# A change to a kernel

A Trainium2 kernel in Tile for eight cores. Each change is traced through the code before it is run; then its result is given, and at the end why.

## The inputs

From the reference program:

~~~python
D_MODEL = 1024
BATCH = 1
SEQ = 512
DEPTH = 2
N_META = 16
ATT_BLOCK = 128
ATT_HEADS = 16
ATT_HEAD_DIM = 64
DN_HEADS = 8
DN_HEAD_DIM = 128
DN_CONV = 4
DN_CHUNK = 64
FFN_DIM = 2816
FFN_CONV = 3
N_ATTN_LAYERS = (DEPTH + 1) // 2
N_DN_LAYERS = DEPTH // 2
ATT_HD = ATT_HEADS * ATT_HEAD_DIM
DN_HD = DN_HEADS * DN_HEAD_DIM
ATT_IN = 4 * ATT_HD + ATT_HEADS
DN_IN = 4 * DN_HD + 2 * DN_HEADS
EPS = 1e-6
NEG = -1e30
kernel_name = "fox_gdn_hybrid_trunk"
_drawn_inputs = setup_float32
def setup_float32(seed: int = 0) -> dict:
    key = jax.random.key(0)
    ks = jax.random.split(key, 24)
    D = D_MODEL
    nrm = lambda k, shape, s: jax.random.normal(k, shape, jnp.float32) * s
    gain = lambda k, shape: 1.0 + 0.1 * jax.random.normal(k, shape, jnp.float32)
    dt = jnp.exp(jax.random.uniform(ks[12], (N_DN_LAYERS, DN_HEADS), jnp.float32,
                                    np.log(1e-3), np.log(1e-1)))
    return {
        "x": nrm(ks[0], (BATCH, SEQ, D), 1.0),
        "meta_tokens": nrm(ks[1], (N_META, D), 1.0),
        "norm_mix_pre": gain(ks[2], (DEPTH, D)),
        "norm_mix_post": gain(ks[3], (DEPTH, D)),
        "norm_ffn_pre": gain(ks[4], (DEPTH, D)),
        "norm_ffn_post": gain(ks[5], (DEPTH, D)),
        "attn_w_in": nrm(ks[6], (N_ATTN_LAYERS, D, ATT_IN), D ** -0.5),
        "attn_b_forget": jax.random.uniform(ks[7], (N_ATTN_LAYERS, ATT_HEADS), jnp.float32, 2.0, 6.0),
        "attn_q_norm": gain(ks[8], (N_ATTN_LAYERS, ATT_HEAD_DIM)),
        "attn_k_norm": gain(ks[9], (N_ATTN_LAYERS, ATT_HEAD_DIM)),
        "attn_w_out": nrm(ks[10], (N_ATTN_LAYERS, ATT_HD, D), ATT_HD ** -0.5),
        "dn_w_in": nrm(ks[11], (N_DN_LAYERS, D, DN_IN), D ** -0.5),
        "dn_conv": nrm(ks[13], (N_DN_LAYERS, DN_CONV, 3 * DN_HD), DN_CONV ** -0.5),
        "dn_a_log": jnp.log(jax.random.uniform(ks[14], (N_DN_LAYERS, DN_HEADS), jnp.float32, 1.0, 16.0)),
        "dn_dt_bias": dt + jnp.log(-jnp.expm1(-dt)),
        "dn_o_norm": gain(ks[15], (N_DN_LAYERS, DN_HEAD_DIM)),
        "dn_w_out": nrm(ks[16], (N_DN_LAYERS, DN_HD, D), DN_HD ** -0.5),
        "ffn_w_up": nrm(ks[17], (DEPTH, D, 2 * FFN_DIM), D ** -0.5),
        "ffn_conv": nrm(ks[18], (DEPTH, FFN_CONV, 2 * FFN_DIM), FFN_CONV ** -0.5),
        "ffn_w_down": nrm(ks[19], (DEPTH, FFN_DIM, D), FFN_DIM ** -0.5),
    }
def setup_float32(seed=0):
    import zlib
    import numpy as np
    out = dict(_drawn_inputs(seed))
    spreads = {}
    factors = {}
    for name, (base, spread) in spreads.items():
        noise = np.random.default_rng([zlib.crc32(name.encode()), seed]).standard_normal(out[name].shape)
        drawn = base * np.exp(spread * noise) if base else spread * noise
        out[name] = __import__('jax').numpy.asarray(drawn.astype(out[name].dtype))
    for name, factor in factors.items():
        out[name] = (out[name] * factor).astype(out[name].dtype)
    return out
def setup_inputs():
    return {k: jnp.asarray(v).astype(jnp.bfloat16) for k, v in setup_float32(0).items()}
~~~

## The kernel

This version passes the check below. Parts that the changes do not touch are left out, as marked.

~~~python
import contextlib
from concourse import bass, mybir
F32 = mybir.dt.float32
I32 = mybir.dt.int32
BF = mybir.dt.bfloat16
AF = mybir.ActivationFunctionType
OP = mybir.AluOpType
AX = mybir.AxisListType
G = [list(range(8))]
EPS = 1e-6
NEG = -1e30
RK, RA, RB = 1.59495378e9, -2.25330471, 2.28251846
DBG = None
REC = None
MANUAL = ("PE", "Activation", "DVE")
NWARM = 84
ORDER = """
x0 wm x0 co p1 x1 qkB1 wm*2 x0 wm*2 ga vB wm*2 x1 x0 qkA0 x1*2 wm*2 x1 wm prA0f x0 co vA wm qkB0 p1 qkA1 qkA0 in
qkA1 wm x1 atB1 vA*2 wm atA0 vB p1 wm qkB0 x0 qkA1 vB qkA0 wm pvB qkA1*2 qkA0 atB0 p1 in vA pvA qkB1 qkB0 qkA0 qkA1
qkB0 vB qkB1*2 re in qkB0 wm qkB1 vA*2 prB1m vA*2 vB qkB0 atB1 atB0 prB0m vB vA*2 ga prA0m wm*2 atB0 vB atB1 atA1 wm
vA atB0 qkA0 atA1*3 prA1f atB1 wm atA0 vB atB0*2 wm vB*2 atA0 atB1*2 atA0 scA wm ga vB ga*2 wm atB1 atB0 atB1 atB0
wm ga*2 vB qkB1 wm ga chB atB1 ga atB1 atA0 atB1 atB0 atA0 atB0*2 atA1*2 wm*2 atA0 wm pa atA0 atB0 wm upB0 atA1 atB0
wm*2 atA0*2 atB0 upA0 atB0 atA1 atA0 atA1 atB1 atA0 atB1 atA1 atB0 atA1 atA0 atB0 atB1 atA0 atA1 pvA atA1 atB0 re
atB0 pa atA1 pvA*2 atB1*2 atB0*2 atB1 wm atB1*2 pvA*3 atB1 pa atB1 atB0 atB1 co atB0 pvA atB1 pvA atB0 dnB1 pa atB1
pvB pvA pvB*3 prA0m pvB prA0m pa prA0m*2 re fiB prA0m pvB*2 prA0m*2 pvB prA0m pa pvB*2 re prA0m*2 re prA0m pvB
poA0m*2 prB0m poA0m prB0m poA0m*2 scB poA0m prB0m dnB0 prB0m dnA0 prB0m*3 poA0m prB0m pa prB0m poA0m*2 prB0m poA0m
prB0m poB0m prB1f poB0m wm poA0m co wm poB0m poA0m wm pa wm poB0m poA0m wm*2 pa poB0m poA0m pa poA0m poB0m poA0m
poB0m*2 chA wm poA0m poB0m poA0m wm upA0 poB0m upA0 poB0m*4 wm upA0 poB0m*3 upA0*4 prA1m upA0*3 poB0m frB wm co upA0
upB0 upA0*2 upB0*2 upA0 upB0 pa dnA0 co dnA0*8 co upB0*3 prB0f dnA0 upB0 co dnA0 prA0f*4 upB0 poA0f upB0 poA0f frA
poA0f*6 upB0*2 wm poA0f wm upB0 poA0f upB0 poA0f*5 upB0 poA0f pa dnB0*6 poA0f*2 frA dnB0*2 wm*2 in frA*2 dnB0 deA*2
dnB0 frA*3 dnB0 prB0f deA prB0f cvA1 prB0f*2 poB0f cvA1 poB0f*2 cvA1 deA poB0f*2 cvA1 poB0f deA chA poB0f*2 deA chA
wm chA poB0f wm frA chA cvA0 poB0f*2 frA upB1 chA cvA2 poB0f cvA0 poB0f chA poB0f*3 frA cvA2 frA wm fiA chA poB0f wm
chA wm cvA0 wm poB0f chA*2 frB*2 cvA2 deA cvA0 frB*2 deB*2 chA*2 deB chA deB chA deB frB chA deB chA frB deB chA frB
deB chA cvB1 cvA2 vqA chA deB cvB1 vqA pa deA wm cvB1 vqA*3 cvB1 chA deB*3 chB vqA chB*2 chA chB frB chA pa chA deB
upA1 chB cvB0 chA chB vqA chA cvB0 vqA chA scA cvB0 chB scA*3 chB scA*2 wm scA*2 chB frB chB cvB0 cvB2 scA cvB2 wm
scA chB*2 scA*2 wm chB scA deB chB*5 wm prA1m cvB2 vqB chB prA1m cvB2 prA1m chB vqB prA1m vqB*2 chB prA1m vqB*2
prA1m chB prA1m dnA1 prA1m*2 vqB prA1m*2 poA1m chB*2 poA1m*2 vqB wm chB*2 poA1m*3 scB wm*2 scB poA1m wm scB*2 poA1m
scB*2 poA1m scB*6 frB poA1m wm*2 poA1m scB poA1m wm scB wm*4 poA1m scB prB1m*3 poA1m prB1m*3 poA1m prB1m*2 poA1m wm
prB1m poA1m prB1m poA1m prB1m poB1m upA1 poB1m*4 upA1 wm poB1m*4 wm upA1 poB1m*2 upA1 poB1m upA1 poB1m upA1 poB1m*2
upA1 poB1m upA1*2 poB1m*2 upB1 upA1*3 upB1 wm upA1 dnA1*5 upB1*8 dnA1 upB1*3 dnA1 upB1 dnA1 dnB1*4 dnA1 dnB1*2 dnA1
dnB1 dnA1 dnB1 prA1f*4 dnB1 wm x1 frB wm poA1f*2 wm poA1f*2 wm dnB1 poA1f dnB1 prB1f*2 poA1f*3 prB1f*2 poB1f poA1f
fiA poB1f*2 wm*2 fiA poB1f wm*6 poB1f*5 wm fiB*2
"""
def input_shard_spec():
    return {}
class Sched:
    def __init__(self, nc):
        self.nc = nc
        self.tasks, self.events, self.pe, self.dve, self.now = {}, {}, 0.0, 0.0, 0.0
        self.log, self.cur = [], None
    def spawn(self, name, gen, rank=5, t=None):
        assert name not in self.tasks, name
        self.tasks[name] = [self.now if t is None else t, (rank, len(self.tasks)), gen, None, self.cur]
    def set(self, name, after=0.0):
        self.events[name] = self.now + after
        if REC is not None:
            REC["ev"][name] = self.cur
    def step(self, name):
        task = self.tasks[name]
        if task[2] is None or (task[3] is not None and task[3] not in self.events):
            return False
        if task[3] is not None:
            task[0] = max(task[0], self.events[task[3]])
        start = max(task[0], self.pe)
        self.now = task[0]
        self.cur = (name, sum(k == name for k, _ in self.log))
        n0 = len(self.nc.cur_bb.bb.instructions) if REC is not None else 0
        try:
            y = next(task[2])
        except StopIteration:
            y = None
        if REC is not None:
            REC["steps"].append((self.cur, task[3], task[4], [i.name for i in list(self.nc.cur_bb.bb.instructions)[n0:]]))
        self.log.append((name, y))
        task[3] = None
        if y is None:
            task[2] = None
        elif isinstance(y, str) or isinstance(y[0], str):
            task[3] = y
        else:
            pe, lat, dve = y if len(y) == 3 else (*y, 0.0)
            t = task[0]
            if pe:
                self.pe = t = start + pe
            if dve:
                self.dve = max(t, self.dve) + dve
            task[0] = (max(t, self.dve) if dve and lat else t) + lat
        return True
    def run(self, order):
        late = []
        for name in order:
            late.append(name)
            again = True
            while again:
                again = False
                for name in late:
                    if name in self.tasks and self.step(name):
                        late.remove(name)
                        again = True
                        break
# ... lines 101 to 114 left out
def pec(n, cols):
    return n * max(cols, 64) / 2300
class Half:
    def __init__(self, s, c0, L, C, blocks, b0):
        self.s, self.c0, self.L, self.C = s, c0, L, C
        self.n = L // 8
        self.blocks = blocks
        self.b0 = b0
        self.nc = -(-L // C)
        self.ct = [min(C, L - i * C) for i in range(self.nc)]
    def __repr__(self):
        return self.s
HA = Half("A", 0, 256, 128, [128, 128], 0)
HB = Half("B", 256, 272, 96, [96, 96, 80], 2)
HS = [HA, HB]
BS = [0, 128, 256, 352, 448, 528]
def kernel(tc, ins, outs):
# ... lines 132 to 134 left out
    V, P = nc.vector, nc.gpsimd
# ... lines 136 to 138 left out
        def _run(f, *a, **k):
            i = f(*a, **k)
            A_.last = A_.last[-5:] + [i]
            return i
        @staticmethod
        def activation(*a, **k):
            return A_._run(nc.scalar.activation, *a, **k)
        @staticmethod
        def copy(*a, **k):
            return A_._run(nc.scalar.copy, *a, **k)
        @staticmethod
        def mul(*a, **k):
            return A_._run(nc.scalar.mul, *a, **k)
    def dump(name, ap):
        if DBG is None:
            return
        d = nc.dram_tensor("dbg_" + name, list(ap.shape), ap.dtype)
        nc.sync.dma_start(out=d[:], in_=ap)
        DBG[name] = "dbg_" + name
    paced = []
    SYNC = mybir.DependencyInfo(mybir.DependencyClass.Sync, mybir.DependencyReason.DATA)
    held, hold = [], []
    def sync(out, in_):
        if hold:
            held.append(lambda: nc.sync.dma_start(out=out, in_=in_))
            return None
        return nc.sync.dma_start(out=out, in_=in_)
    def load(out, in_, depth=2):
        if hold:
            held.append(lambda: load(out, in_, depth))
            return None
        d = nc.sync.dma_start(out=out, in_=in_)
        if len(paced) >= depth:
            tc.add_manual_dep(d.ins, paced[-depth].ins.name, SYNC, reason="pace")
        paced.append(d)
        return d
    NOSYNC = mybir.DependencyInfo(mybir.DependencyClass.NoSync, mybir.DependencyReason.DATA)
    epoch = {"load": None, "users": []}
    SETS = {AF.Ln: ("natural_log_exp_and_others",), AF.Tanh: ("exp_and_others", "gelu_apprx_tanh_and_others"),
            AF.Exp: ("natural_log_exp_and_others", "exp_and_others"), AF.Gelu_apprx_tanh: ("gelu_apprx_tanh_and_others",)}
    def table(name):
        if epoch.get("name") == name:
            return
        i = nc.scalar.preload_act_table_set(name)
        for u in epoch["users"] + A_.last + ([epoch["load"]] if epoch["load"] is not None else []):
            tc.add_manual_dep(i.ins, u.ins.name, NOSYNC, reason="table")
        epoch["load"], epoch["users"], epoch["name"] = i, [], name
    def act(out, in_, func, **k):
        if epoch.get("name") not in SETS[func]:
            table(SETS[func][0])
        i = nc.scalar.activation(out, in_, func, **k)
        tc.add_manual_dep(i.ins, epoch["load"].ins.name, NOSYNC, reason="table")
        epoch["users"].append(i)
        return i
    with (
# ... lines 194 to 198 left out
    ):
        ep_c = tc.sbuf_pool(name="ep", bufs=1)
        ep = ep_c.__enter__()
        def ps(shape=None, dt=F32):
            return pp.tile(shape or [128, 512], dt, name="ps", tag="ps", bufs=8)
        def mm(o, l, r, s=True, e=True):
            return nc.tensor.matmul(o, l, r, start=s, stop=e)
        def tmp(shape, dt, name, tag=None, bufs=2):
            early = name[:2] in ("xn", "rq", "lf", "ch", "nc", "PT", "os", "mx", "mn") or name in ("sq", "rc")
            return (ep if early else sp).tile(shape, dt, name=name, tag=tag or name, bufs=bufs)
        x = ins["x"][0]
        meta = ins["meta_tokens"]
        xr = ep.tile([64, 1024], BF, name="xr")
        mt = ep.tile([16, 1024], BF, name="mt")
        w0 = wp.tile([128, 8, 516], BF, name="w0")
        win = ins["attn_w_in"][0].rearrange("(k p) c -> p k c", p=128)
        ident = cp.tile([128, 128], BF, name="ident")
        V.memset(ident[:], 1.0)
        P.affine_select(out=ident[:], in_=ident[:], pattern=[[-1, 128]], compare_op=OP.is_equal, fill=0.0, base=0, channel_multiplier=1)
        prm1 = cp.tile([16, 128], BF, name="prm1")
        prmq = cp.tile([2, 128], BF, name="prmq")
        prm2 = cp.tile([49, 128], BF, name="prm2")
        bfr = cp.tile([1, 2], BF, name="bfr")
        bf2 = cp.tile([1, 2], BF, name="bf2")
        fcr = cp.tile([12, 352], BF, name="fcr")
        dcr = cp.tile([4, 3, 128], BF, name="dcr")
# ... lines 225 to 229 left out
        for s in range(4):
            if s == 2:
                hold.append(1)
            load(w0[:, :, s * 128:(s + 1) * 128], win[:, :, bass.ds(pid * 128 + 1024 * s, 128)], 4)
            if s == 1:
                for j, n in enumerate(["attn_q_norm", "attn_k_norm"]):
                    nc.sync.dma_start(out=prmq[j:j + 1, :].rearrange("o (h d) -> o h d", h=2),
                                        in_=ins[n][0:1, :].unsqueeze(1).to_broadcast([1, 2, 64]))
                nc.sync.dma_start(out=bfr[:, 0:2], in_=ins["attn_b_forget"][0:1, bass.ds(pid * 2, 2)])
                nc.sync.dma_start(out=w0[:, :, 512:514], in_=win[:, :, bass.ds(pid * 2 + 4096, 2)])
        def load_params():
            for j, n in enumerate(["norm_mix_post", "norm_ffn_pre", "norm_ffn_post"]):
                sync(out=prm2[j * 16:j * 16 + 16, :], in_=ins[n].rearrange("l (k p) -> (l k) p", p=128))
            sync(out=prm2[48:49, :], in_=ins["dn_o_norm"][0:1, :])
            sync(out=bf2[:, 0:1], in_=ins["dn_a_log"][0:1, bass.ds(pid, 1)])
            sync(out=bf2[:, 1:2], in_=ins["dn_dt_bias"][0:1, bass.ds(pid, 1)])
            for l in range(2):
                for gu in range(2):
                    r = (l * 2 + gu) * 3
                    sync(out=fcr[r:r + 3, :], in_=ins["ffn_conv"][l][:, bass.ds(pid * 352 + gu * 2816, 352)])
            sync(out=dcr[:], in_=ins["dn_conv"][0].rearrange("t (s c) -> t s c", s=3)[:, :, bass.ds(pid * 128, 128)])
        def load_wo(l, src):
            t = wp.tile([128, 8, 1024], BF, name=f"wo{l}", tag="wo")
            src = src.rearrange("(k p) n -> p k n", p=128)
            for k in range(8):
                load(t[:, k], src[:, k])
            return t
        load_params()
        cat = nc.dram_tensor("cat", [128, 1024], BF)
        sync(out=cat[0:16, :], in_=meta[:, :])
        sync(out=cat[16:128, :].rearrange("(r a) c -> r a c", a=16), in_=x[0:224, :].rearrange("(r b a) c -> r b a c", b=2, a=16)[:, 1])
        xo = [ep.tile([H.n, 1024], BF, name=f"xo{H.s}") for H in HS]
# ... lines 262 to 265 left out
        def load_up(l):
            t = wp.tile([128, 8, 704], BF, name=f"up{l}")
            src = ins["ffn_w_up"][l].rearrange("(k p) c -> p k c", p=128)
            for k in range(0, 8, 2):
                for gu in range(2):
                    load(t[:, k:k + 2, gu * 352:gu * 352 + 352], src[:, k:k + 2, bass.ds(pid * 352 + gu * 2816, 352)])
            return t
        def load_down(l):
            t = wp.tile([128, 3, 1024], BF, name=f"down{l}")
            for m in range(3):
                n = 128 if m < 2 else 96
                load(t[0:n, m], ins["ffn_w_down"][l][bass.ds(pid * 352 + m * 128, n), :])
            return t
        up0 = load_up(0)
        dw0 = load_down(0)
        w1 = wp.tile([128, 8, 512], BF, name="w1")
        win1 = ins["dn_w_in"][0].rearrange("(k p) c -> p k c", p=128)
        wba = wp.tile([128, 8, 2], BF, name="wba")
# ... lines 284 to 290 left out
        blk64 = cp.tile([128, 128], BF, name="blk64")
        V.memset(blk64[:], 0.0)
        V.memset(blk64[0:64, 0:64], 1.0 / 64)
        V.memset(blk64[64:128, 64:128], 1.0 / 64)
        warm = cp.tile([128, 512], BF, name="warm")
        V.memset(warm[:], 0.0)
        onesD = cp.tile([128, 128], BF, name="onesD")
        V.memset(onesD[:], 1.0 / 1024)
        onerow = cp.tile([1, 128], BF, name="onerow")
        V.memset(onerow[:], 1.0)
        epsrow = cp.tile([1, 64], BF, name="epsrow")
        V.memset(epsrow[:], EPS)
        epsc = cp.tile([128, 2], F32, name="epsc")
        V.memset(epsc[:, 0:1], EPS)
        V.memset(epsc[:, 1:2], 1.0)
        eps = epsc[:, 0:1]
        one = epsc[:, 1:2]
        maskU = cp.tile([128, 128], BF, name="maskU")
        triw = cp.tile([128, 272], BF, name="triw")
        mall = cp.tile([34, 1], F32, name="mall")
        V.memset(maskU[:], 0.0)
        V.memset(triw[:], 1.0)
        V.memset(mall[:], 0.0)
        pc = cp.tile([128, 128], F32, name="pc")
        scb = cp.tile([128, 4], F32, name="scb")
        gq8 = cp.tile([128, 1], F32, name="gq8")
        gok = cp.tile([128, 1], F32, name="gok")
        ealog = cp.tile([128, 1], F32, name="ealog")
        fcc = cp.tile([128, 3, 12], F32, name="fcc")
        dcc = cp.tile([128, 12], F32, name="dcc")
        dgs = cp.tile([128, 12, 128], BF, name="dgs")
        def params1():
            t = ps([128, 64], BF)
            nc.tensor.transpose(t[:, 0:16], prm1[:], ident[0:16, 0:16])
            V.tensor_copy(pc[:, 0:16], t[:, 0:16])
            ev("pc")
            yield 0.1, 0
            t = ps([128, 64], BF)
            nc.tensor.transpose(t[:, 0:2], prmq[:], ident[0:2, 0:2])
            V.tensor_copy(pc[:, 65:67], t[:, 0:2])
            V.tensor_scalar(gq8[:], pc[:, 65:66], 0.125, None, OP.mult)
            ev("pq")
            yield 0.1, 0
            t = ps()
            mm(t[:, 0:2], onerow[:], bfr[:])
            V.tensor_copy(scb[:, 0:2], t[:, 0:2])
            ev("pb")
            yield 0.1, 0
        def params2():
            t = ps([128, 64], BF)
            nc.tensor.transpose(t[:, 0:49], prm2[:], ident[0:49, 0:49])
            V.tensor_copy(pc[:, 16:65], t[:, 0:49])
            V.tensor_scalar(gok[:], pc[:, 64:65], 0.5, None, OP.mult)
            t = ps()
            mm(t[:, 0:2], onerow[:], bf2[:])
            V.tensor_copy(scb[:, 2:4], t[:, 0:2])
            act(ealog[:], scb[:, 2:3], AF.Exp)
            t = ps([128, 3, 12], BF)
            for m in range(3):
                M = 128 if m < 2 else 96
                nc.tensor.transpose(t[0:M, m], fcr[:, m * 128:m * 128 + M], ident[0:12, 0:12])
            V.tensor_copy(fcc[:, 0:2], t[:, 0:2])
            V.tensor_copy(fcc[0:96, 2], t[0:96, 2])
            t = ps([128, 3, 4], BF)
            for s in range(3):
                nc.tensor.transpose(t[:, s], dcr[:, s], ident[0:4, 0:4])
            V.tensor_copy(dcc[:], t[:].rearrange("p s t -> p (s t)"))
        def rsqrt(dst, src, shape, nm):
            y = tmp(shape, F32, "rsy" + nm)
            q = tmp(shape, F32, "rsq" + nm)
            V.tensor_scalar(y[:].bitcast(I32), src.bitcast(I32), -0.5, RK, OP.mult, OP.add)
            yield 0, 0.12, 0.1
            V.tensor_tensor(q[:], y[:], y[:], OP.mult)
            yield 0, 0.12, 0.1
            V.tensor_tensor(q[:], q[:], src, OP.mult)
            yield 0, 0.12, 0.1
            h2 = tmp(shape, F32, "rsh" + nm)
            V.scalar_tensor_tensor(h2[:], q[:], RA, q[:], OP.add, OP.mult)
            yield 0, 0.12, 0.1
            V.scalar_tensor_tensor(dst, h2[:], RB, y[:], OP.add, OP.mult)
            yield 0, 0.12, 0.1
        wos, ups, dws = (wo0, wo1), (up0, up1), (dw0, dw1)
        aT = ep.tile([128, 8, 528], BF, name="aT")
        ms = ep.tile([128, 6], F32, name="ms")
        def gains(w):
            return pc[:, 0:8].unsqueeze(2).to_broadcast([128, 8, w])
        def t_x(i):
            n = 64 if i else 16
            src = xr if i else mt
            m = ms[0:n, 3 * i:3 * i + 1]
            m2 = ms[0:n, 3 * i + 1:3 * i + 3]
            sq = ep.tile([n, 1024], BF, name=f"xn{i}")
            A_.activation(sq[:, 0:512], src[:, 0:512], AF.Square, scale=1.0 / 32, accum_out=m2[:, 0:1])
            V.scalar_tensor_tensor(sq[:, 512:], src[:, 512:], 1.0 / 1024, src[:, 512:], OP.mult, OP.mult, accum_out=m2[:, 1:2])
            yield 0, 0
            V.tensor_tensor(m, m2[:, 0:1], m2[:, 1:2], OP.add)
            act(m, m, AF.Ln, bias=eps[0:n])
            act(m, m, AF.Exp, scale=-0.5)
            yield 0, 0
            d = ep.tile([n, n], BF, name=f"dg{i}")
            V.tensor_scalar(d[:], ident[0:n, 0:n], m, None, OP.mult)
            yield 0, 0
            t = ps([128, 8, 64])
            for k in range(8):
                mm(t[:, k, 0:n], src[:, k * 128:(k + 1) * 128], d[:])
            yield "pc"
            if i == 0:
                V.tensor_tensor(aT[:, :, 0:16], t[:, :, 0:16], gains(16), OP.mult)
                ev("meta")
                yield 0.1, 0
                return
            parts = []
            for H, c, w in ((HA, 0, 30), (HB, 30, 34)):
                a = ep.tile([128, 8, w], BF, name="xt" + H.s)
                made = V.tensor_tensor(a[:], t[:, :, c:c + w], gains(w), OP.mult)
                parts.append((H, a, w))
            yield 0.1, 0
            hold.clear()
            last = None
            for f in held:
                d = f()
                if last is None:
                    tc.add_manual_dep(d.ins, made.ins.name, SYNC, reason="pace")
                else:
                    tc.add_manual_dep(d.ins, last.ins.name, NOSYNC, reason="pace")
                last = d
            ev("ld")
            pairs = []
            for H, a, w in parts:
                c = 16 if H is HA else H.c0
                pairs.append((a[:], aT[:, :, c:c + 8 * w].rearrange("p k (r t) -> p k r t", t=w)))
            exchange(*pairs, repeat="R p k f -> S p k R f")
            ev(("x", HA))
            ev(("x", HB))
            yield 0, 0
        def t_warm():
            for _ in range(NWARM):
                mm(ps()[:], ident[:], warm[:])
                yield 0.26, 2.5
        qa = ep.tile([128, 2, 528], BF, name="qa")
        ka = ep.tile([128, 2, 528], BF, name="ka")
        P.memset(ka[96:128], 1.0)
        va = ep.tile([128, 5, 2, 65], BF, name="va")
        gate = ep.tile([128, 5, 128], BF, name="gate")
        zf = ep.tile([128, 5, 2], F32, name="zf")
        lfx = ep.tile([128, 5, 2, 34], BF, name="lfx")
        car = ep.tile([34, 1], F32, name="car")
        ogs = [ep.tile([128, 128], BF, name=f"og{b}") for b in range(5)]
        sch = Sched(nc)
        ev = sch.set
        def t_init():
            V.memset(qa[64:128], 1.0)
            yield 0, 0
            V.memset(ka[64:96], 0.0)
            yield 0, 0
            V.memset(va[:, :, :, 64:65], 2.0)
            V.memset(zf[:], 0.0)
            V.memset(lfx[:], 0.0)
            ev("init")
            yield 0, 0
        def t_qk(H, s):
            cs = slice(H.c0, H.c0 + H.L)
            yield "meta"
            yield ("x", H)
            p = ps()
            for k in range(8):
                mm(p[:, 0:H.L], w0[:, k, s * 128:(s + 1) * 128], aT[:, k, cs], k == 0, k == 7)
            sq = tmp([128, 272], BF, "sq")
            A_.activation(sq[:, 0:H.L], p[:, 0:H.L], AF.Square)
            yield pec(8, H.L), 0.45
            yield "pq"
            p2 = ps()
            mm(p2[:, 0:H.L], blk64[:], sq[:, 0:H.L])
            r = tmp([128, 272], F32, "rqk")
            act(r[:, 0:H.L], p2[:, 0:H.L], AF.Ln, bias=eps)
            act(r[:, 0:H.L], r[:, 0:H.L], AF.Exp, scale=-0.5)
            gc = gq8[:] if s == 0 else pc[:, 66:67]
            dst = qa if s == 0 else ka
            for hh in range(2):
                sl = slice(64 * hh, 64 * hh + 64)
                V.scalar_tensor_tensor(dst[0:64, hh, cs], p[sl, 0:H.L], gc[sl], r[sl, 0:H.L], OP.mult, OP.mult)
            yield pec(1, H.L), 2.0
            ev(("qk", H, s))
        def t_v(H):
            yield "meta"
            yield ("x", H)
            yield "ld"
            yield "pb"
            for j, nb in enumerate(H.blocks):
                b = H.b0 + j
                p = ps()
                for k in range(8):
                    mm(p[0:nb, 0:258], aT[:, k, BS[b]:BS[b] + nb], w0[:, k, 256:514], k == 0, k == 7)
                V.tensor_tensor(zf[0:nb, b], p[0:nb, 256:258], scb[0:nb, 0:2], OP.add)
                V.tensor_copy(va[0:nb, b, :, 0:64], p[0:nb, 0:128].rearrange("p (h d) -> p h d", h=2))
                A_.copy(ogs[b][0:nb], p[0:nb, 128:256])
                yield pec(8, 258), 0
            yield 0, 0.5
            bs = slice(H.b0, H.b0 + len(H.blocks))
            nb = len(H.blocks)
            lf = tmp([128, 3, 2], F32, "lf")
            A_.activation(lf[:, 0:nb], zf[:, bs], AF.Abs)
            act(lf[:, 0:nb], lf[:, 0:nb], AF.Exp, scale=-1.0)
            act(lf[:, 0:nb], lf[:, 0:nb], AF.Ln, bias=one)
            ev(("ln", H))
            V.scalar_tensor_tensor(lf[:, 0:nb], zf[:, bs], 0.0, lf[:, 0:nb], OP.min, OP.subtract)
            hi = tmp([128, 3, 2], BF, "lfh")
            V.tensor_copy(hi[:, 0:nb], lf[:, 0:nb])
            for d in range(2):
                V.tensor_copy(lfx[:, bs, 0, d:d + 33:32], lf[:, 0:nb])
            for d in range(2):
                V.tensor_tensor(lfx[:, bs, 1, d:d + 33:32], lf[:, 0:nb], hi[:, 0:nb], OP.subtract)
            yield 0, 2.2
            yield "c0"
            p = ps()
            for j, kb in enumerate(H.blocks):
                for e in range(2):
                    c = BS[H.b0 + j] - H.c0
                    mm(p[0:34, c:H.L], lfx[0:kb, H.b0 + j, e, :], triw[0:kb, 0:H.L - c], j == 0 and e == 0, j == nb - 1 and e == 1)
            c = p[0:34, 0:H.L]
            chi = tmp([34, 272], BF, "chi", bufs=1)
            ncf = tmp([34, 272], F32, "ncf", bufs=1)
            if H is HA:
                A_.activation(chi[:, 0:H.L], c, AF.Copy, scale=-1.0)
                V.tensor_scalar(ncf[:, 0:H.L], c, -1.0, None, OP.mult)
                V.tensor_copy(car[:], p[0:34, H.L - 1:H.L])
            else:
                V.tensor_scalar(ncf[:, 0:H.L], c, car[:], -1.0, OP.add, OP.mult)
                A_.copy(chi[:, 0:H.L], ncf[:, 0:H.L])
            for hh in range(2):
                r = slice(32 * hh, 32 * hh + 2)
                V.scalar_tensor_tensor(ka[64:66, hh, H.c0:H.c0 + H.L], chi[r, 0:H.L], mall[r], ncf[r, 0:H.L], OP.mult, OP.add)
            yield pec(4, 200), 1.6
            ev(("c", H))
        def t_gates():
            yield ("ln", HA)
            yield ("ln", HB)
            table("exp_and_others")
            for b in range(5):
                nb = BS[b + 1] - BS[b]
                act(gate[0:nb, b], ogs[b][0:nb], AF.Tanh, scale=0.5)
                V.tensor_scalar(gate[0:nb, b], gate[0:nb, b], 1.0, None, OP.add)
                yield 0, 0
            yield 0, 0
            ev("exp")
        def t_res():
            yield "ld"
            yield 0, 0
            for H, t in zip(HS, xo):
                p = ps([128, 8, 34], BF)
                for k in range(8):
                    nc.tensor.transpose(p[:, k, 0:H.n], t[:, k * 128:(k + 1) * 128], ident[0:H.n, 0:H.n])
                h = ap.tile([128, 8, H.n], F32, name=f"h0{H.s}", tag="h" + H.s, bufs=2)
                V.tensor_copy(h[:], p[:, :, 0:H.n])
                H.h = h
                yield pec(8, 64), 0
            ev("res")
        def t_params():
            yield "ld"
            yield 0, 0
            params2()
            yield 0.4, 0
            ev("params")
            yield from make_fdg(0)
            ev(("fdg", 0))
            for j in range(12):
                P.tensor_scalar(dgs[:, j], ident[:], dcc[:, j:j + 1], None, OP.mult)
                if j % 2:
                    yield 0, 0
            ev("dgs")
            yield from make_fdg(1)
            ev(("fdg", 1))
        def t_att(H, hh):
            c0, L, nb = H.c0, H.L, len(H.blocks)
            tg = f"{H.s}{hh}"
            mns = []
            mxps = []
            if H is HB:
                yield ("qk", HA, 1)
                yield ("qk", HB, 0)
                yield ("c", HA)
                for j, nq in enumerate(H.blocks):
                    b = H.b0 + j
                    mxp = tmp([128, 2], F32, "mxp" + tg, bufs=3)
                    s0 = ps()
                    mm(s0[0:nq, 0:256], qa[0:66, hh, BS[b]:BS[b] + nq], ka[0:66, hh, 0:256])
                    V.tensor_reduce(mxp[0:nq, 0:1], s0[0:nq, 0:256], AX.X, OP.max)
                    mxps.append(mxp)
                    yield pec(1, 256), 0, 0.35
            yield ("qk", H, 0)
            yield ("qk", H, 1)
            yield ("c", H)
            yield "exp"
            yield "c0"
            for j, nq in enumerate(H.blocks):
                b = H.b0 + j
                ql = qa[0:66, hh, BS[b]:BS[b] + nq]
                s1 = ps()
                d0 = BS[b] - c0
                if d0:
                    mm(s1[0:nq, 0:d0], ql, ka[0:66, hh, c0:c0 + d0])
                dg = s1[0:nq, d0:d0 + nq]
                mm(dg, ql, ka[0:66, hh, BS[b]:BS[b] + nq], True, False)
                mm(dg, ident[0:nq, 0:nq], maskU[0:nq, 0:nq], False, True)
                mn = tmp([128, 1], BF, "mn" + tg, bufs=3)
# ... lines 596 to 599 left out
                else:
                    V.tensor_reduce(mn[0:nq], s1[0:nq, 0:d0 + nq], AX.X, OP.max, negate=True)
                mns.append((mn, d0, nq))
                yield pec(2, d0 + nq), 0, 0.35
            yield 0, 0.3, 0.01
            pr = ps()
            for mn, d0, nq in mns:
                mm(pr[96:97, d0:d0 + nq], mn[0:nq], ident[0:nq, 0:nq])
            A_.copy(qa[96:97, hh, c0:c0 + L], pr[96:97, 0:L])
            yield pec(3, 64) + 0.1, 0.5
            if hh == 0:
                H.pt = ep.tile([128, 2 * (H.b0 + nb), 272], BF, name="pt" + H.s, tag="pt" + H.s)
# ... lines 612 to 615 left out
            for b in range(H.b0 + nb):
                kb = BS[b + 1] - BS[b]
                q0 = max(BS[b], c0)
                N = c0 + L - q0
                s2 = ps()
                kl = ka[0:97, hh, BS[b]:BS[b] + kb]
                if b >= H.b0:
                    mm(s2[0:kb, 0:kb], kl, qa[0:97, hh, q0:q0 + kb], True, False)
# ... lines 624 to 634 left out
        def t_pv(H):
# ... lines 636 to 639 left out
            ob = ap.tile([128, 8, H.n], BF, name="ob" + H.s, tag="ob" + H.s)
            obf = ob[:].rearrange("p r t -> p (r t)")
            osbs = []
            for j, nq in enumerate(H.blocks):
# ... lines 644 to 646 left out
                for hh in range(2):
                    for kbi in range(b + 1):
                        kb = BS[kbi + 1] - BS[kbi]
                        pt, q0 = H.PT[hh, kbi]
                        mm(po[0:nq, hh], pt[0:kb, BS[b] - q0:BS[b] - q0 + nq], va[0:kb, kbi, hh, :], kbi == 0, kbi == b)
                rc = tmp([128, 2], F32, "rc", bufs=4)
                V.reciprocal(rc[0:nq], po[0:nq, :, 64])
                for hh in range(2):
                    V.scalar_tensor_tensor(osb[0:nq, hh * 64:hh * 64 + 64], po[0:nq, hh, 0:64], rc[0:nq, hh:hh + 1], gate[0:nq, b, hh * 64:hh * 64 + 64], OP.mult, OP.mult)
                osbs.append((osb, b, nq))
                yield pec(2 * (b + 1), 64), 0
            yield 0, 0.6
            for osb, b, nq in osbs:
                t = ps([128, 128], BF)
                nc.tensor.transpose(t[:, 0:nq], osb[0:nq, :], ident[0:nq, 0:nq])
                A_.copy(obf[:, BS[b] - H.c0:BS[b] - H.c0 + nq], t[:, 0:nq])
                yield 0.05, 0
            yield 0, 0.4
            if H is HA:
                dump("obA", ob[:])
            send_heads(H, ob, 0)
            yield 0, 1.7
            ev(("oT", H, 0))
        turn = []
        def exchange(*pairs, **pat):
            turn.append(0)
            with tc.collective(replica_groups=G, shared_outs=[d for _, d in pairs], sems=len(pairs), stream=len(turn) % 2) as cc:
                incs = [cc.remote_dma_broadcast_einops(d, s, remote_sem=r, **pat) for (s, d), r in zip(pairs, cc.sems)]
                for (_, d), r, inc in zip(pairs, cc.sems, incs):
                    cc.wait_inc(r, inc, acquire=[d])
        def send_heads(H, ob, l):
            H.oT = ap.tile([128, 8, H.n], BF, name="oT" + H.s, tag="oT" + H.s)
            exchange((ob[:], H.oT[:]), rearrange="R p S f -> S p R f")
        def gather(H, an):
            g = ap.tile([128, 8, 8, H.n], BF, name="g" + H.s, tag="g" + H.s)
            exchange((an[:], g[:]), repeat="R p k f -> S p k R f")
            H.g = g[:].rearrange("p k r f -> p k (r f)")
# ... lines 684 to 686 left out
            def gcol(base):
                return pc[:, base:base + 8].unsqueeze(2).to_broadcast([128, 8, n])
# ... lines 689 to 703 left out
        def t_post(H, l, ffn, f, gpost, gpre, gcol):
            n = H.n
            def stat(src):
                sq = tmp([128, 8, n], BF, "sqn" + H.s)
                A_.activation(sq[:], src, AF.Square)
                return sq
            def stat2(sq):
                p = ps()
                mm(p[:, 0:n], onerow[:], epsrow[:, 0:n], True, False)
                for k in range(8):
                    mm(p[:, 0:n], onesD[:], sq[:, k, :], False, k == 7)
                r = tmp([128, n], BF, "rst" + H.s)
                yield pec(9, n), 0.1
                yield from rsqrt(r[:], p[:, 0:n], [128, n], H.s)
                return r[:].unsqueeze(1).to_broadcast([128, 8, n])
# ... lines 719 to 724 left out
            if gpre is None:
                hb = ap.tile([128, 8, n], BF, name="hb" + H.s)
# ... lines 727 to 732 left out
            hn = ap.tile([128, 8, n], F32, name="hn", tag="h" + H.s, bufs=2)
# ... lines 734 to 740 left out
            an = ap.tile([128, 8, n], BF, name="an", tag="an" + H.s)
# ... lines 742 to 747 left out
        for H in HS:
            gbs[H] = ap.tile([128, 3, H.L], BF, name="gb" + H.s)
        ucs = [ap.tile([128, 530], BF, name=f"uc{i}") for i in range(6)]
        for u in ucs:
            V.memset(u[:, 0:2], 0.0)
        PEC = [(2, 0), (2, 1)]
        fdg = cp.tile([128, 2, 4, 3, 128], BF, name="fdg")
        def make_fdg(l):
            for i, (m, gu) in enumerate(PEC):
                M = 128 if m < 2 else 96
                for tp in range(3):
                    c = (l * 2 + gu) * 3 + tp
                    V.tensor_scalar(fdg[0:M, l, i, tp, 0:M], ident[0:M, 0:M], fcc[0:M, m, c:c + 1], None, OP.mult)
                yield 0, 0
        def t_up(H, l):
            n, L, c0 = H.n, H.L, H.c0
            gb = gbs[H]
            yield ("g", H, l, False)
# ... lines 766 to 773 left out
            def conv(m, gu):
                M = 128 if m < 2 else 96
                u = ucs[m * 2 + gu]
                p = ps()
                for tp in range(3):
                    mm(p[0:M, 0:L], fdg[0:M, l, PEC.index((m, gu)), tp, 0:M], u[0:M, tp + c0:tp + c0 + L], tp == 0, tp == 2)
                if gu == 0:
                    gl = tmp([128, 272], BF, "gl" + H.s)
                    act(gl[0:M, 0:L], p[0:M, 0:L], AF.Gelu_apprx_tanh)
                    res[m, 0] = gl[0:M, 0:L]
                else:
                    res[m, 1] = p[0:M, 0:L]
            def prod(m):
                M = 128 if m < 2 else 96
                V.tensor_tensor(gb[0:M, m, :], res[m, 0], res[m, 1], OP.mult)
            for m in range(3):
                M = 128 if m < 2 else 96
                for gu in range(2):
# ... lines 792 to 795 left out
                    u = ucs[m * 2 + gu]
                    A_.copy(u[0:M, 2 + c0:2 + c0 + L], p[0:M, 0:L])
                    yield pec(8, L), 0
                    if (m, gu) in PEC:
# ... lines 800 to 804 left out
                    elif gu == 0:
# ... lines 806 to 808 left out
                        for tp in (1, 0):
                            V.scalar_tensor_tensor(y[0:M, 0:L], u[0:M, tp + c0:tp + c0 + L], cw[:, tp:tp + 1], y[0:M, 0:L], OP.mult, OP.add)
                        res[m, 0] = y[0:M, 0:L]
                    else:
# ... lines 813 to 816 left out
                        for tp, d in ((1, y), (0, yb)):
                            V.scalar_tensor_tensor(d[0:M, 0:L], u[0:M, tp + c0:tp + c0 + L], cw[:, tp:tp + 1], y[0:M, 0:L], OP.mult, OP.add)
                        res[m, 1] = yb[0:M, 0:L]
                    if gu == 1:
# ... lines 821 to 833 left out
        def t_down(H, l):
# ... lines 835 to 837 left out
            part = ap.tile([128, 8, 8, n], BF, name="ps" + H.s, tag="ps" + H.s)
            for m in range(8):
                p = ps()
                for kt in range(3):
                    K = 128 if kt < 2 else 96
# ... lines 843 to 846 left out
            recv = ap.tile([128, 8, 8 * n], BF, name="pr" + H.s, tag="pr" + H.s)
# ... lines 848 to 851 left out
        trs = cp.tile([128, 128], BF, name="trs")
        ones1 = cp.tile([128, 128], BF, name="ones1")
        maskA = cp.tile([128, 128], BF, name="maskA")
        bands = {b: cp.tile([128, 128], BF, name=f"band{b}") for b in (16, 32, 64)}
        offs = {b: cp.tile([128, 128], BF, name=f"off{b}") for b in (16, 32, 64)}
        tri = triw
        ntri = cp.tile([128, 128], BF, name="ntri")
        def t_const():
# ... lines 860 to 863 left out
            yield 0, 0
            ev("c0")
            yield "exp"
            V.memset(ones1[:], 1.0)
# ... lines 868 to 884 left out
        def t_front(H):
            yield ("g", H, 0, True)
            if H is HA:
# ... lines 888 to 891 left out
                pools["ncs"] = [gp.tile([128, 531], BF, name=f"nc{s}") for s in range(3)]
                for u in pools["ncs"]:
                    P.memset(u[:, 0:3], 0.0)
            else:
                yield ("fr", HA)
                yield ("tanh", HA)
            gp = pools["gp"]
            L, C, n = H.L, H.C, H.nc
            T = n * C
# ... lines 901 to 910 left out
            for s in (1, 0, 2):
                p = ps()
                for k in range(8):
                    mm(p[:, 0:L], w1[:, k, s * 128:(s + 1) * 128], g[:, k, :], k == 0, k == 7)
                (V.tensor_copy if s == 1 else A_.copy)(pools["ncs"][s][:, 3 + H.c0:3 + H.c0 + L], p[:, 0:L])
                yield pec(8, L), 0, 0.35 if s == 1 else 0
                sch.spawn(f"cv{H.s}{s}", t_conv(H, s), 3, sch.pe + 0.45)
# ... lines 918 to 926 left out
            H.sog = gp.tile([128, T], BF, name="sog" + H.s)
# ... lines 928 to 932 left out
        def t_conv(H, s):
            gp = pools["gp"]
            L, T = H.L, H.nc * H.C
            u = pools["ncs"][s]
            p2 = ps()
            for tp in range(4):
                mm(p2[:, 0:L], dgs[:, 4 * s + tp], u[:, tp + H.c0:tp + H.c0 + L], tp == 0, tp == 3)
            yield pec(4, L), 0
            yield ("lnd", H)
            th = tmp([128, 272], BF, "th")
            act(th[:, 0:L], p2[:, 0:L], AF.Tanh, scale=0.5)
            a = gp.tile([128, T], BF, name=f"act{s}" + H.s)
# ... lines 945 to 953 left out
        def t_dec(H, pb):
            gp = pools["gp"]
            L, C, n = H.L, H.C, H.nc
            T = n * C
            def new(nm, shape, dt=BF):
                return gp.tile(shape, dt, name=nm + H.s)
# ... lines 960 to 970 left out
            act(za[:], za[:], AF.Exp, scale=-1.0)
            if H is HA:
                act(za[:], za[:], AF.Ln, bias=one[0:C])
            H.beta = new("beta", [C, n], F32)
# ... lines 975 to 1046 left out
        def t_chunk(H):
# ... lines 1048 to 1051 left out
            T = n * C
            tg = H.s
            def new(nm, shape, dt=BF, tag=None, bufs=1):
                return gp.tile(shape, dt, name=nm + tg, tag=(tag or nm) + tg, bufs=bufs)
            def bc(m):
                return m[0:C, 0:C].unsqueeze(1).to_broadcast([C, n, C])
# ... lines 1058 to 1077 left out
            A = new("Am", [C, n, C])
# ... lines 1079 to 1095 left out
            def bmm(l, r, add=None):
                p = ps()
                for b in range(n):
                    d = p[0:C, b * C:(b + 1) * C]
                    if add is not None:
                        mm(d, ident[0:C, 0:C], add[:, b], True, False)
                    mm(d, l[:, b], r[:, b], add is None, True)
                return p[0:C, 0:T]
            def flat(t):
                return t[:].rearrange("p b c -> p (b c)")
# ... lines 1106 to 1130 left out
            def cb(m):
                return m.unsqueeze(2).to_broadcast([C, n, 128])
# ... lines 1133 to 1137 left out
            for b in (16, 32, 64):
                R = new(f"R{b}", [C, n, C], tag="r", bufs=2)
# ... lines 1140 to 1147 left out
                X = Xn
# ... lines 1149 to 1151 left out
            W = new("W", [C, n, 128])
# ... lines 1153 to 1175 left out
        def t_vq(H, vb, vrow):
            gp = pools["gp"]
            C, n = H.C, H.nc
            T = n * C
# ... lines 1180 to 1193 left out
            H.QT = gp.tile([C, n, C], BF, name="QT" + tg)
            V.tensor_tensor(H.QT[:].rearrange("p b c -> p (b c)"), pk[0:C, 0:T], H.dT[:].rearrange("p b c -> p (b c)"), OP.mult)
            H.qd = gp.tile([128, T], BF, name="qd" + tg)
# ... lines 1197 to 1205 left out
            H.qe = gp.tile([C, n], F32, name="qe" + tg)
# ... lines 1207 to 1209 left out
        def t_scan(H):
            yield ("chunk", H)
            if H is HB:
                yield ("state", HA)
            gp = pools["gp"]
            C, n = H.C, H.nc
            tg = H.s
            S = pools.get("S")
            ob = ap.tile([128, 8, H.n], BF, name="ob1" + tg, tag="ob" + tg)
            obf = ob[:].rearrange("p r t -> p (r t)")
            var = gp.tile([C, n], F32, name="var" + tg)
            po = ps()
            for b in range(n):
                sl = slice(b * C, (b + 1) * C)
                S0 = S
                if not (H is HB and b == n - 1):
# ... lines 1226 to 1229 left out
                    S = gp.tile([128, 128], BF, name=f"S{tg}{b}")
# ... lines 1231 to 1243 left out
            ro = gp.tile([C, n], F32, name="ro" + tg)
            yield from rsqrt(ro[:], var[:], [C, n], "o" + tg)
            orow = gp.tile([C, n, 128], BF, name="orow" + tg)
# ... lines 1247 to 1256 left out
        def t_final(H):
            yield ("out", H)
            if H is HA:
                pools["c"].__exit__(None, None, None)
                pools["c"] = tc.sbuf_pool(name="op", bufs=1)
# ... lines 1262 to 1264 left out
            yt = [op.tile([n, 512], BF, name=f"yt{H.s}{j}") for j in range(2)]
            ya = [op.tile([n, 8, 512], BF, name=f"ya{H.s}{j}") for j in range(2)]
# ... lines 1267 to 1272 left out
            exchange(*[(a[:], b[:]) for a, b in zip(yt, ya)], repeat="R p f -> S p R f")
            if H is HA:
                pools["ya"] = ya
                return
            for j, a in enumerate(pools["ya"]):
                o = out[0][:, j * 512:(j + 1) * 512]
                nc.scalar.dma_start(out=o[0:16, :], in_=a[16:32, 0])
                nc.sync.dma_start(out=o[16:240].rearrange("(r p) f -> p r f", p=HA.n), in_=a[:, 1:8])
            for j, a in enumerate(ya):
                nc.sync.dma_start(
                    out=out[0][240:512, j * 512:(j + 1) * 512].rearrange("(r p) f -> p r f", p=n), in_=a[:])
        for i in (1, 0):
            sch.spawn(f"x{i}", t_x(i), 0)
        for H in HS:
            for s in range(2):
                sch.spawn(f"qk{H.s}{s}", t_qk(H, s))
        for H in HS:
            sch.spawn("v" + H.s, t_v(H))
        sch.spawn("ga", t_gates())
        sch.spawn("in", t_init(), 0)
        sch.spawn("wm", t_warm(), 9)
        sch.spawn("p1", params1(), 0)
        sch.spawn("re", t_res())
        sch.spawn("pa", t_params())
        sch.spawn("co", t_const(), 8)
        for H in HS:
            for hh in range(2):
                sch.spawn(f"at{H.s}{hh}", t_att(H, hh), 4)
            sch.spawn("pv" + H.s, t_pv(H), 3)
        for l in range(2):
            if l == 1:
                for H in HS:
                    sch.spawn("fr" + H.s, t_front(H), 5)
                    sch.spawn("ch" + H.s, t_chunk(H), 3)
                    sch.spawn("sc" + H.s, t_scan(H), 1)
            for H in HS:
                sch.spawn(f"pr{H.s}{l}m", t_proj(H, l, False), 0)
                sch.spawn(f"up{H.s}{l}", t_up(H, l), 6)
                sch.spawn(f"dn{H.s}{l}", t_down(H, l), 5.5)
                sch.spawn(f"pr{H.s}{l}f", t_proj(H, l, True), 5)
        for H in HS:
            sch.spawn("fi" + H.s, t_final(H), 0)
        with contextlib.ExitStack() as es:
# ... lines 1316 to 1320 left out
~~~

## The check

Each version is built for the chip and then run in the instruction-level simulator with its race detector on. The run must end, and the outputs must be finite and agree with the reference within bounds. A version can fail by a data race, a semaphore race, a deadlock, NaN or inf, wrong values, a read of memory that it has not written, or a refusal by the build. The simulator fills memory that was never written with NaN and refuses most reads of bytes that still belong to an earlier tile. Tile gives a tile its slot at its first write; tiles of one tag take their slots in the order in which the code first writes them, while other ready work may be reordered; a deadlock over slots is found when the kernel is built.

## Change 1, to the kernel above

~~~diff
--- before.py
+++ after.py
@@ -13,7 +13,7 @@
 DBG = None
 REC = None
 MANUAL = ("PE", "Activation", "DVE")
-NWARM = 84
+NWARM = 92
 ORDER = """
 x0 wm x0 co p1 x1 qkB1 wm*2 x0 wm*2 ga vB wm*2 x1 x0 qkA0 x1*2 wm*2 x1 wm prA0f x0 co vA wm qkB0 p1 qkA1 qkA0 in
 qkA1 wm x1 atB1 vA*2 wm atA0 vB p1 wm qkB0 x0 qkA1 vB qkA0 wm pvB qkA1*2 qkA0 atB0 p1 in vA pvA qkB1 qkB0 qkA0 qkA1
@@ -370,7 +370,7 @@
             V.scalar_tensor_tensor(dst, h2[:], RB, y[:], OP.add, OP.mult)
             yield 0, 0.12, 0.1
         wos, ups, dws = (wo0, wo1), (up0, up1), (dw0, dw1)
-        aT = ep.tile([128, 8, 528], BF, name="aT")
+        aT = {H: ep.tile([128, 8, H.L], BF, name="aT" + H.s) for H in HS}
         ms = ep.tile([128, 6], F32, name="ms")
         def gains(w):
             return pc[:, 0:8].unsqueeze(2).to_broadcast([128, 8, w])
@@ -395,7 +395,7 @@
                 mm(t[:, k, 0:n], src[:, k * 128:(k + 1) * 128], d[:])
             yield "pc"
             if i == 0:
-                V.tensor_tensor(aT[:, :, 0:16], t[:, :, 0:16], gains(16), OP.mult)
+                V.tensor_tensor(aT[HA][:, :, 0:16], t[:, :, 0:16], gains(16), OP.mult)
                 ev("meta")
                 yield 0.1, 0
                 return
@@ -417,8 +417,8 @@
             ev("ld")
             pairs = []
             for H, a, w in parts:
-                c = 16 if H is HA else H.c0
-                pairs.append((a[:], aT[:, :, c:c + 8 * w].rearrange("p k (r t) -> p k r t", t=w)))
+                c = 16 if H is HA else 0
+                pairs.append((a[:], aT[H][:, :, c:c + 8 * w].rearrange("p k (r t) -> p k r t", t=w)))
             exchange(*pairs, repeat="R p k f -> S p k R f")
             ev(("x", HA))
             ev(("x", HB))
@@ -429,7 +429,6 @@
                 yield 0.26, 2.5
         qa = ep.tile([128, 2, 528], BF, name="qa")
         ka = ep.tile([128, 2, 528], BF, name="ka")
-        P.memset(ka[96:128], 1.0)
         va = ep.tile([128, 5, 2, 65], BF, name="va")
         gate = ep.tile([128, 5, 128], BF, name="gate")
         zf = ep.tile([128, 5, 2], F32, name="zf")
@@ -443,6 +442,8 @@
             yield 0, 0
             V.memset(ka[64:96], 0.0)
             yield 0, 0
+            V.memset(ka[96:128], 1.0)
+            yield 0, 0
             V.memset(va[:, :, :, 64:65], 2.0)
             V.memset(zf[:], 0.0)
             V.memset(lfx[:], 0.0)
@@ -454,7 +455,7 @@
             yield ("x", H)
             p = ps()
             for k in range(8):
-                mm(p[:, 0:H.L], w0[:, k, s * 128:(s + 1) * 128], aT[:, k, cs], k == 0, k == 7)
+                mm(p[:, 0:H.L], w0[:, k, s * 128:(s + 1) * 128], aT[H][:, k, :], k == 0, k == 7)
             sq = tmp([128, 272], BF, "sq")
             A_.activation(sq[:, 0:H.L], p[:, 0:H.L], AF.Square)
             yield pec(8, H.L), 0.45
@@ -480,7 +481,7 @@
                 b = H.b0 + j
                 p = ps()
                 for k in range(8):
-                    mm(p[0:nb, 0:258], aT[:, k, BS[b]:BS[b] + nb], w0[:, k, 256:514], k == 0, k == 7)
+                    mm(p[0:nb, 0:258], aT[H][:, k, BS[b] - H.c0:BS[b] - H.c0 + nb], w0[:, k, 256:514], k == 0, k == 7)
                 V.tensor_tensor(zf[0:nb, b], p[0:nb, 256:258], scb[0:nb, 0:2], OP.add)
                 V.tensor_copy(va[0:nb, b, :, 0:64], p[0:nb, 0:128].rearrange("p (h d) -> p h d", h=2))
                 A_.copy(ogs[b][0:nb], p[0:nb, 128:256])
~~~

### Trace

1. The hunks, in order.
   - `NWARM` goes from 84 to 92, so `t_warm` has eight more matmuls into tag `ps`. `ORDER` is only context and keeps its text.
   - `aT` becomes a dict of two tiles, `aTA` [128,8,256] and `aTB` [128,8,272].
   - `t_x(0)` writes `aT[HA][:, :, 0:16]`.
   - `t_x(1)` sends into `aT[H]` from column 16 for A and column 0 for B.
   - `P.memset(ka[96:128], 1.0)` leaves the body.
   - `t_init` gains `V.memset(ka[96:128], 1.0)` and one more `yield`, before the memsets of `va`, `zf` and `lfx`.
   - `t_qk` reads `aT[H][:, k, :]`, and `t_v` reads `aT[H]` at `BS[b] - H.c0`.

2. Split of `aT`: do the indices fit? A: meta fills 0:16 and the exchange fills 16:16+8*30 = 256, which equals L. B: 0:8*34 = 272, which equals L. Together they hold 528 columns, as before, so space is unchanged apart from padding.
   - `t_qk` for B reads all 272 columns, for A all 256, and `p[:, 0:H.L]` matches them. `cs` still indexes `qa` and `ka`, which remain 528 wide.
   - `t_v`, first block of A: b=0, columns 0:128. Last of A: b=1, columns 128:256. B: b=2 gives 0:96, b=3 gives 96:192, b=4 gives 448-256=192 to 272.
   - All bytes have a writer. `t_qk` and `t_v` yield on "meta" and `("x", H)`, so program order places the writes first.
   - `exchange` acquires both destinations, and the two are now separate tiles, each with its own semaphore. The indices and order hold.

3. `ka[96:128]` on VectorE: is the operand legal, and is it written before its reader? It starts at partition 96, covers 32 partitions, and is an SBUF memset in BF. The read is `kl = ka[0:97, ...]` in `t_att`. `t_qk` writes only `dst[0:64]`, and the carry writes `ka[64:66]`, so no earlier value is overwritten. Where the memset falls in program order depends on the steps of `t_init`, taken next.

4. Steps of `t_init` against `ORDER`. Each name in `ORDER` permits one `next()`, since `run` appends the name to `late` and removes it after one successful `step`. Occurrences of `in`: end of line 1, line 2 ("p1 in vA"), line 3 ("re in qkB0"), line 13 ("wm*2 in frA*2"). That is four.
   - Before: three yields plus the ending `next()`, four steps. The third, on line 3, ran the `va`, `zf` and `lfx` memsets and `ev("init")`.
   - After: step 1 `qa`, step 2 `ka[64:96]`, step 3 `ka[96:128]` on line 3, step 4 the `va`, `zf`, `lfx` memsets, on line 13. `t_init` itself waits on nothing, so each `in` is consumed where it stands.

5. Is the same true of the warm count, as a check on this reading? `wm` per line: 11, 4, 4, 4, 6, 2, 1, 0, 0, 6, 4, 0, 4, 0, 4, 2, 1, 2, 2, 4, 8, 2, 1, 4, 9. The sum is 85, which is 84 yields plus the ending step. So `ORDER` was fitted to the old counts. With 92, 85 matmuls are issued in order and the generator is left unfinished. What `run` does with unfinished generators afterwards is in the left-out lines. Seven missing or trailing warm matmuls change no data.

6. Who reads `zf`, `lfx` and `va` before line 13? `t_v` is printed in full and yields on "meta", `("x", H)`, "ld", "pb", then "c0". None is "init". Its first four `next()` calls reach the waits and the fifth makes block 0.
   - For B: line 1 has one `vB`, line 2 two, line 3 one ahead of `in`, then the fifth after `in`. For A: line 1 one, line 2 three, the fifth on line 3 after `in`. The old order thus placed the memsets just ahead of the first block by position alone.
   - Now both `t_v` tasks run through lines 3 to 5, far ahead of line 13.

7. First unwritten read, by hand. `V.tensor_tensor(zf[0:nb, b], ...)` writes 128 partitions for b=0,1; 96 for b=2,3; 80 for b=4. Then `A_.activation(lf[:, 0:nb], zf[:, bs], AF.Abs)` reads all 128 partitions. For B, partitions 96:128 of b=2,3 and 80:128 of b=4 have no writer yet; only `V.memset(zf[:], 0.0)` covers them, and it comes later in program order. Tile's dependencies follow that order, so the memset is held behind the read.

8. Do other reads share it? `lfx` is written at columns `d:d + 33:32`, that is 0, 32, 1, 33. The matmul takes `lfx[0:kb, b, e, :]`, all 34 columns, so columns 2 to 31 are unwritten; rows 2 to 31 of that result reach `chi` and `ncf`. `va[:, :, :, 64:65]` has only the late memset as writer; `t_pv` reads `va[0:kb, kbi, hh, :]`, 65 columns, and `rc` takes the reciprocal of column 64. The `pvA` and `pvB` steps stand on lines 2 to 8. Part of `t_pv` is left out, so a wait on "init" there cannot be excluded, and such a wait would cover `va` only.

9. Could a hidden line save `zf` and `lfx`? Both are named only in printed lines: their allocation, `t_init` and `t_v`. The left-out part of `run` follows the loop that steps by name, and the call that passes `ORDER` is unseen; if the tail asserts that every generator ended, the build would stop instead. That cannot be settled from print.

10. Weighing. The `aT` split and the VectorE memset hold. The extra `yield` moves the three memsets from line 3 to line 13 of an unchanged `ORDER`, after `t_v` has read `zf` and `lfx`. The earliest fault is the Abs over unwritten partitions of `zf` for half B, certain from program order. NaN would follow through `va` column 64 if reads were let pass, and an unseen completeness check is the lesser alternative. The forecast is a read of never-written memory.

Verdict before the run: it reads memory that it has not written, or goes out of bounds (chance of passing: 6 in 100).

### Result

The version read memory that it had not written, or went out of bounds.

~~~text
concourse.bass_interp.WorkerFailure: Worker process crashed during simulation: 1 (exit code 1), 2 (exit code 1), 3 (exit code 1), 5 (exit code 1), 6 (exit code 1), 7 (exit code 1), 8 (exit code 1)
Worker 1 raised RuntimeError: Attempt to read data for sbuf tensor lfx_185 (id: 52) accessed memory that's partially uninitialized
(The other workers' errors are in this exception's `raised`, and on stderr.)
~~~

## Trying a fix

Step 8 found it: worker 1's lfx_185 (id 52), partially uninitialized, is lfx, whose columns 2 to 31 step 8 leaves unwritten. Step 4 names the trigger, t_init's added yield. Putting both ka memsets in one step returns the va, zf and lfx clears to line 3.

~~~diff
--- before.py
+++ after.py
@@ -442,5 +442,4 @@
             yield 0, 0
             V.memset(ka[64:96], 0.0)
-            yield 0, 0
             V.memset(ka[96:128], 1.0)
             yield 0, 0
~~~

The third `in` again clears zf, lfx and va before either t_v reaches block 0, so all three late clears are cured together. The ka memset moves to line 2, still ahead of its readers. The aT indices fit. The failing run reached simulation, so unfinished warm matmuls did not stop the build. Remaining risks are a left-out use of aT and the two-tile exchange; both look small. Chance of passing: 90 in 100.

The patched version passed the check.

The run confirms that the unwritten reads are gone and that the split `aT` passes; no run tested that split alone, and the patched version was not run on a chip. The patch cures the fault and gives up only the separate step for `ka[96:128]`. `t_v` still has no wait on "init": adding one would state the order, but would cost one more `vA` and one more `vB` step.

## Why change 1 failed

Each `ORDER` entry allows one `next()`, and Tile's dependencies follow the order in which the code issues instructions. A clear issued after a read is therefore held behind that read. This comes from `run` and from the stated behaviour of Tile. Before the change, only the place of the third `in` put the clears of `zf` and `lfx` ahead of `t_v`. The added `yield` moved them to the fourth `in`, on line 13, behind the `lfx` matmuls of both halves.

On a chip the stray `lfx` columns reach only output rows 2 to 31, and `chi[r]`, `ncf[r]` use rows 0, 1, 32 and 33, so that read is harmless. The late 2.0 in `va` column 64 would spoil the softmax denominators, unless left-out lines of `t_pv` wait for "init"; this is unsettled and not run.

The trace in hindsight. Step 4 decided it. Steps 7 and 10 are false on which read comes first: "First unwritten read, by hand" and "The earliest fault is the Abs over unwritten partitions of `zf`". Half A fills all 128 partitions of `zf` for b=0,1; its `lfx` matmul is the tenth `vA` entry, on line 3, while half B's Abs is the ninth `vB` entry, on line 4. Step 8 had the right bytes but ranked them second.

The failing run reached simulation, so the refusal that step 9 feared did not occur, and the patched version keeps `NWARM = 92`, which closes step 5's doubt about the build. The `va` doubt in step 8 rests on left-out `t_pv` lines and stays open for the failing version; the patched version restores that memset to line 3.

To carry over. When a change adds a `yield` to a task driven by a fixed order list, count the task's entries against its steps and find where each later write now lands, especially for readers such as `t_v` that wait on no event for it.
